# A change to a kernel

A Trainium2 kernel in raw Bass. Each change is traced through the code before it is run; then its result is given, and at the end why.

## The inputs

From the reference program:

~~~python
D_MODEL = 1024
BATCH = 1
SEQ = 256
DEPTH = 2
D_FF = 2816
CHUNK = 128
A_GROUPS = 8
A_GROUP_DIM = 128
A_WIDTH = A_GROUPS * A_GROUP_DIM
B_HEAD_DIM = 64
B_WIDTH = D_MODEL
B_HEADS = B_WIDTH // B_HEAD_DIM
DECAY_LORA = 64
AAA_LORA = 64
MV_LORA = 32
GATE_WIDTH = 2 * D_MODEL
SHIFT_WIDTH_FIRST = 3 * B_WIDTH + DECAY_LORA + AAA_LORA
SHIFT_WIDTH_REST = SHIFT_WIDTH_FIRST + MV_LORA
IN_WIDTH_FIRST = GATE_WIDTH + 2 * A_WIDTH + SHIFT_WIDTH_FIRST
IN_WIDTH_REST = GATE_WIDTH + 2 * A_WIDTH + SHIFT_WIDTH_REST
NORM_EPS = 1e-6
LN_EPS = 1e-5
GN_EPS = 64e-5
_first_inputs = first_inputs
_narrow_inputs = first_inputs
GRID_W = 64
CTX_LEN = 256
N_MIXERS = 3
HEAD_DIM = 64
ROPE_BASE = 10000.0
ROPE_PAIRS_PER_AXIS = HEAD_DIM // 4
Q_BLOCK = 128
NEG_INF = -1e30
DIFF_HEADS = D_MODEL // (2 * HEAD_DIM)
NA_HEADS = D_MODEL // HEAD_DIM
NA_KH_MAX = 8
NA_KW = 16
SWA_HEADS = D_MODEL // HEAD_DIM
SWA_KV_HEADS = SWA_HEADS // 4
SWA_WINDOW = 128
CONV_W = 3
def setup_inputs(seed=0):
    out = dict(first_inputs(seed))
    for name, value in second_inputs(seed + 1).items():
        if name != "x":
            out[name + "_2"] = value
    return out
def setup_inputs(seed=0):
    import zlib
    import numpy as np
    out = dict(_drawn_inputs(seed))
    spreads = {}
    factors = {'ada_b_2': 2.918,
     'norm_mix_2': 5.543,
     'ffn_conv_b_2': 7.887,
     'a_subln_2': 5.155,
     'b_rpb_2': 4.207}
    for name, (base, spread) in spreads.items():
        noise = np.random.default_rng([zlib.crc32(name.encode()), seed]).standard_normal(out[name].shape)
        drawn = base * np.exp(spread * noise) if base else spread * noise
        out[name] = __import__('jax').numpy.asarray(drawn.astype(out[name].dtype))
    for name, factor in factors.items():
        out[name] = (out[name] * factor).astype(out[name].dtype)
    return out
~~~

## The kernel

This version passes the check below. Parts that the changes do not touch are left out, as marked.

~~~python
from contextlib import ExitStack, contextmanager
import numpy as np
import concourse.bass as bass
from concourse import mybir
F32 = mybir.dt.float32
F32R = mybir.dt.float32r
ACT = mybir.ActivationFunctionType
ALU = mybir.AluOpType
AX = mybir.AxisListType
P = 128
D = 1024
T = 256
NT = T // P
# ... lines 14 to 16 left out
LORA = 64
MV = 32
CHUNK = 64
HEADS = 16
HD = 64
SHIFT = (3 * D + 2 * LORA, 3 * D + 2 * LORA + MV)
UNIT = 2048
RAW, SPLIT = 2, 4
# ... lines 25 to 37 left out
def constants():
    a = np.arange(P)
    row, col = a[:, None], a[None, :]
# ... lines 41 to 63 left out
    ar = (t // 64).astype(np.float32)[:, None] * inv
# ... lines 65 to 72 left out
V_W0, V_A0, V_KK, V_KA, V_RK, V_GNG, V_GNB, V_LNG, V_LNB, V_V0 = range(10)
V_FINAL, V_OUT = 20, 21
NVEC = V_OUT + 1
# ... lines 76 to 79 left out
NCOL = G_SUB + 1
def stream_plan():
    plan, at = {}, 0
# ... lines 83 to 95 left out
PLAN, NUNITS = stream_plan()
PB_END = [PLAN[f"gate_a{l}"][0] for l in range(2)]
# ... lines 98 to 100 left out
Q_PART, K_PART, V_PART = range(3)
# ... lines 102 to 112 left out
class Counts:
    def __init__(self, eng, sems):
        self.eng, self.sems = eng, sems
        self.base, self.local, self.i, self.per = {}, {}, None, {}
    def next(self, view, k=1):
        if self.i is None:
            self.base[view] = self.base.get(view, 0) + k
            return self.base[view]
        self.local[view] = self.local.get(view, 0) + k
        return self.i * self.per[view] + (self.base.get(view, 0) + self.local[view])
    @contextmanager
    def loop(self, n, per):
        with self.eng.Fori(0, n) as i:
            self.i, self.per, self.local = i, per, {}
            yield i
            assert self.local == per, (self.local, per)
# ... lines 129 to 135 stand in the diff
        top = nc.sbuf_base
        base = (top + 63) // 64 * 64
        place = {"at": base}
        def sb(name, shape, dt=F32, at=None):
            size = 4 * int(np.prod(shape[1:]))
            if at is None:
                at = place["at"]
                place["at"] += (size + 31) // 32 * 32
# ... lines 144 to 149 stand in the diff
        ADW = sb("ADW", [P, ADA_SLOTS, UNIT], at=ring)
        X = sb("X", [P, NT, D])
        HA_hi, HA_lo = sb("HA_hi", [P, KT, T], F32R), sb("HA_lo", [P, KT, T], F32R)
        K_ = sb("K_", [P, NCONST])
        COL = sb("COL", [P, NCOL])
        SS = sb("SS", [P, 32])
        RS = sb("RS", [P, 32])
        ST = sb("ST", [P, 64])
        RN = ST[:, 60:62]
        BN = sb("BN", [P, NT, HEADS])
        GAM = sb("GAM", [P, 32])
        MODC = sb("MODC", [P, 2, 4, KT, 2])
        MODS = sb("MODS", [P, 2, 2, KT, 2])
        CB = sb("CB", [P, KT, 32])
        GT = sb("GT", [P, 2, 2, 2, KT])
        arena = place["at"]
        KB = 1024
        def ar(name, kib, shape, dt=F32):
            return sb(name, shape, dt, at=arena + int(kib * KB))
# ... lines 169 to 171 left out
        BC = ar("BC", 64, [P, 2, D])
        TF = ar("TF", 72, [P, 2, 512])
        HB_hi, HB_lo = ar("HB_hi", 78, [P, KT, T], F32R), ar("HB_lo", 86, [P, KT, T], F32R)
        R, K, V = ar("R", 0, [P, NT, D]), ar("K", 8, [P, NT, D]), ar("V", 16, [P, NT, D])
        KK, AA = ar("KK", 24, [P, NT, D]), ar("AA", 32, [P, NT, D])
# ... lines 177 to 189 stand in the diff
        LG = ar("LG", 72, [P, 8, 256])
        XX, TM = ar("XX", 40, [P, 8, 2, CHUNK]), ar("TM", 44, [P, 8, CHUNK])
        PM, U = ar("PM", 46, [P, 2, 4, CHUNK]), ar("U", 48, [P, 2, 4, CHUNK])
# ... lines 193 to 198 left out
        QTX, QTC = ar("QTX", 8, [P, KT, T]), ar("QTC", 16, [P, KT, T])
# ... lines 200 to 203 left out
        SC = ar("SC", 0, [P, 2, 2, 512])
# ... lines 205 to 220 left out
        MM = ctx.enter_context(nc.psum_tensor("MM", [P, 2, 512], F32))
        M = [MM[:, i, :] for i in range(2)]
        A4 = [ACC[0][:, 0, :], ACC[0][:, 1, :], ACC[1][:, 0, :], ACC[1][:, 1, :]]
# ... lines 224 to 236 stand in the diff
                 "s_zero", "wst_land", "va_ready", "gelu_ready", "gate_ready", "const_land", "x_land",
                 "ctx_land", "cc_land", "cc_ready", "mod_stored", "lam_ready", "lam_exp",
                 "lam_land", "q_ready", "sc_ready", "max_ready", "prob_ready", "mix_ready", "at_ready",
# ... lines 240 to 242 left out
        sem = {n: ctx.enter_context(nc.semaphore(n)) for n in names}
        block = ctx.enter_context(nc.Block())
        def row(v):
            return vecs[v:v + 1, :].broadcast_to([P, D])
        def whole(t):
            return t[:, :, :].rearrange("p t n -> p (t n)")
        def heads(t):
            return t[:, :, :].rearrange("p t (h d) -> p (t h) d", d=HD)
        def shifted(l, n):
            if n == 0:
                return LOR[:, :, 0:SHIFT[l] - 3 * D], SHIFT[l] - 3 * D, 3 * D
            half = (n - 1) % 2
            return (R, K, V)[(n - 1) // 2][:, :, 512 * half:512 * half + 512], 512, 512 * (n - 1)
# ... lines 256 to 260 left out
        def place(n, at=0):
# ... lines 262 to 285 left out
        def _(eng):
            for u in range(RAW):
                eng.dma_start(raw[:, u, :], wstream[u]).then_inc(sem[f"land{u}"], 16)
            def stream(a, b):
                for u in range(a, a + a % RAW):
                    eng.wait_ge(sem["lo_ready"], u + 1 - RAW)
                    eng.dma_start(raw[:, u % RAW, :], wstream[u]).then_inc(sem[f"land{u % RAW}"], 16)
                with eng.Fori((a + 1) // RAW, b // RAW) as i:
                    for s in range(RAW):
                        eng.wait_ge(sem["lo_ready"], i * RAW + (s + 1 - RAW))
                        eng.dma_start(raw[:, s, :], wstream[bass.ds(i * RAW + s, 1), :, :]
                                      .rearrange("a p n -> p (a n)")).then_inc(sem[f"land{s}"], 16)
                for u in range(b // RAW * RAW, b):
                    eng.wait_ge(sem["lo_ready"], u + 1 - RAW)
                    eng.dma_start(raw[:, u % RAW, :], wstream[u]).then_inc(sem[f"land{u % RAW}"], 16)
            def modulation(l):
                for n in range(ADA_UNITS):
                    if n < ADA_SLOTS:
                        eng.wait_ge(sem["unit_done"], PB_END[l] - SPLIT + n // 2 + 1)
                    else:
                        eng.wait_ge(sem["ada_used"], ADA_UNITS * l + n + 1 - ADA_SLOTS)
                    eng.dma_start(ADW[:, ada_slot(l, n), :], wada[ADA_UNITS * l + n]) \
# ... lines 308 to 316 stand in the diff
        @block.tensor
        def _(pe):
            c = Counts(pe, sem)
            def phase():
                pe.drain().then_inc(sem["phase_done"], 1)
                pe.wait_ge(sem["phase_done"], c.next("phase_done", 4))
# ... lines 323 to 325 left out
            def unit_wide(h_hi, h_lo, part, width=512, tiles=NT, mid=None):
                pe.wait_ge(sem["lo_ready"], c.next("lo_ready"))
# ... lines 328 to 340 left out
            def block_wide(h_hi, h_lo, fresh=False, between=None, **k):
                pe.wait_ge(sem[f"acc_free{st['b'] % 2}"], c.next(f"acc_free{st['b'] % 2}"))
# ... lines 343 to 360 left out
            def down(mid=None):
                for n in range(2):
                    pe.wait_ge(sem[f"acc_free{(st['b'] + n) % 2}"], c.next(f"acc_free{(st['b'] + n) % 2}"))
                for j in range(FT // 2 - 2):
                    pe.wait_ge(sem["feat_ready"], c.next("feat_ready"))
                    pe.wait_ge(sem["lo_ready"], c.next("lo_ready"))
# ... lines 367 to 371 left out
                for j in (FT // 2 - 2, FT // 2 - 1):
                    pe.wait_ge(sem["feat_ready"], c.next("feat_ready"))
                    pe.wait_ge(sem["lo_ready"], c.next("lo_ready"))
# ... lines 375 to 394 left out
            def features(src, wait):
# ... lines 396 to 410 left out
            def row_rates(s, first=False):
# ... lines 412 to 415 left out
                last.then_inc(sem["rb_ready"], 1)
# ... lines 417 to 442 left out
            def mixer(l):
# ... lines 444 to 446 left out
                pe.wait_ge(sem["lora_tanh"], c.next("lora_tanh"))
# ... lines 448 to 451 left out
                if l:
                    for t in range(NT):
                        last = pe.transpose(bank[0:MV, T + P * t:T + P * t + P], LOR[:, t, P:P + MV], ident())
                last.then_inc(sem["tp_ready"], 1)
                st["tp"] += 1
# ... lines 457 to 463 stand in the diff
                        for n in range(2):
                            last = mm(ACC[st["b"] % 2][:, n, :], LORT[:, part, P * t:P * t + P],
                                      w[:, 512 * n:512 * n + 512], start=True, stop=True)
                        last.then_inc(sem["acc_ready"], 1)
                        st["b"] += 1
                def sums(t, tri):
                    if tri == C_TRIX:
                        pe.wait_ge(sem["sig_ready"], c.next("sig_ready"))
                    pe.wait_ge(sem[f"acc_free{st['b'] % 2}"], c.next(f"acc_free{st['b'] % 2}"))
                    for n in range(2):
                        last = mm(ACC[st["b"] % 2][:, n, :], K_[:, tri:tri + P], T1[:, t, 512 * n:512 * n + 512],
# ... lines 475 to 487 stand in the diff
                mod_units(l, 4, 6)
                sums(1, C_TRIX)
                for t in range(NT):
                    for q in range(KT):
                        last = mm(M[0][:, 4 * q + 2 * t:4 * q + 2 * t + 2], T1[:, t, P * q:P * q + P],
                                  K_[:, C_CHUNK:C_CHUNK + 2], start=True, stop=True)
                last.then_inc(sem["gam_ready"], 1)
                mod_units(l, 6, 8)
# ... lines 496 to 503 left out
                if l:
                    pe.transpose(M[0][0:CHUNK, 0:P], GT[:, :, :, :, :].rearrange("p l w s k -> p (l w s k)"),
                                 ident()).then_inc(sem["gt_ready"], 1)
# ... lines 507 to 510 left out
                for t in range(NT):
                    pe.wait_ge(sem[f"acc_free{st['b'] % 2}"], c.next(f"acc_free{st['b'] % 2}"))
# ... lines 513 to 515 left out
                    last.then_inc(sem["acc_ready"], 1)
# ... lines 517 to 528 left out
            def mod_units(l, a, b):
                for n in range(a, b):
                    group, k = divmod(n, 8)
                    bank = MOD_BANK[group]
                    pe.wait_ge(sem[f"ada_land{n % ADA_SLOTS}"], c.next(f"ada_land{n % ADA_SLOTS}", 16))
                    for j in range(4):
                        last = mm(bank[32 * j:32 * j + 32, :], CB[:, k, :],
                                  ADW[:, ada_slot(l, n), 512 * j:512 * j + 512], start=k == 0, stop=k == 7)
                    last.then_inc(sem["ada_used"], 1)
            def mod_sums(l, group):
                pe.wait_ge(sem["ada_copied"], 3 * l + group + 1)
# ... lines 540 to 544 left out
                last.then_inc(sem["ada_sum"], 1)
            def wkv_parallel(l, g, t):
# ... lines 547 to 572 left out
                for h in range(2):
                    pe.wait_ge(sem["xt_ready"], c.next("xt_ready"))
                    for n in range(4):
                        for tok in CHUNKS:
                            last = mm(TP[h][tok, CHUNK * n:CHUNK * n + CHUNK], XX[tok, 4 * h + n, 1, :],
# ... lines 578 to 583 stand in the diff
                            mm((M, Y_)[a][n % 2][side(ch, n), place(n)], LG[tok, n, P + CHUNK * a:P + CHUNK * a + CHUNK],
                               V[tok, t, head(g, n)], start=n < 2, stop=False)
                for j in range(1, 6):
# ... lines 587 to 778 left out
        class Side:
# ... lines 780 to 793 left out
            def pair(self):
                self.b += 1
                return ACC[(self.b - 1) % 2]
# ... lines 797 to 799 left out
            def acc_free(self):
                return sem[f"acc_free{(self.b - 1) % 2}"]
# ... lines 802 to 814 left out
        def _(act):
            e = Side(act)
            c = e.c
            def phase():
                act.drain().then_inc(sem["phase_done"], 1)
                act.wait_ge(sem["phase_done"], c.next("phase_done", 4))
# ... lines 821 to 826 left out
                    act.activation(w_hi[:, s, :], unit, ACT.Copy).then_inc(sem["hi_ready"], 1)
# ... lines 828 to 832 left out
                last.then_inc(sem["ss_ready"], 1)
                root(2)
            def root(n, dst=None, at=0):
                act.wait_ge(sem["rs_pre"], c.next("rs_pre"))
# ... lines 837 to 849 left out
                last.then_inc(sem["ss_ready"], 1)
# ... lines 851 to 858 left out
                last.then_inc(sem["ss_ready"], 1)
# ... lines 860 to 909 left out
            def evacuate(dst, name, func=ACT.Identity, width=512, ahead=2):
# ... lines 911 to 915 left out
                act.drain().then_inc(e.acc_free(), 1)
                split(ahead)
            def cols(t, j):
                return t[:, :, 512 * j:512 * j + 512]
            def mod_copy(l, group):
                act.wait_ge(sem["ada_used"], ADA_UNITS * l + 8 * group + 8)
                act.activation(ADAS[:, group % 2, :], MOD_BANK[group][:, :], ACT.Copy).then_inc(sem["ada_copied"], 1)
            def wkv(l, n):
# ... lines 924 to 933 left out
                for j in range(1, 6):
# ... lines 935 to 943 left out
                    if n >= 2 and j in (2, 3):
                        act.wait_ge(sem["ada_used"], ADA_UNITS * l + 16 + 4 * (n - 2) + 2 * (j - 1))
# ... lines 946 to 952 left out
            def mixer(l):
# ... lines 954 to 957 left out
                if l == 0:
# ... lines 959 to 963 left out
                    act.activation(CB[:, :, :].rearrange("p k (s n) -> p k s n", s=2),
                                   CC[:, :].rearrange("p (k s) -> p k s", s=2).unsqueeze(3).broadcast_to([P, KT, 2, 16]),
                                   ACT.Copy).then_inc(sem["cc_ready"], 1)
                evacuate(cols(R, 1), "p_ready")
                act.wait_ge(sem["mix_done"], c.next("mix_done"))
                act.activation(LOR[:, :, 0:LORA], LOR[:, :, 0:LORA], ACT.Tanh).then_inc(sem["lora_tanh"], 1)
# ... lines 970 to 975 stand in the diff
                    last = act.activation(LORT[rows, part, :], bank[rows, 0:T], ACT.Copy)
                if l:
                    last = act.activation(LORT[0:MV, 2, :], bank[0:MV, T:2 * T], ACT.Copy)
                last.then_inc(sem["lora_tr"], 1)
# ... lines 980 to 994 stand in the diff
                        act.wait_ge(sem["acc_ready"], c.next("acc_ready"))
                        acc = e.pair()
                        for sign in signs:
                            if n >= 2:
                                act.wait_ge(sem["exp_used"], c.next("exp_used"))
                            act.activation(EX[:, n % 2, :], acc[:, :, :].rearrange("p t n -> p (t n)"), ACT.Exp,
                                           scale=sign).then_inc(sem["exp_ready"], 1)
                            n += 1
                        act.drain().then_inc(e.acc_free(), 1)
# ... lines 1004 to 1037 left out
            def project(l):
# ... lines 1039 to 1046 left out
                for j, (s, part, half) in enumerate(projections(l)):
                    if part == V_PART:
# ... lines 1049 to 1051 left out
                        act.drain().then_inc(e.acc_free(), 1)
# ... lines 1053 to 1066 left out
            def take_turned(s, part, groups):
                for g in groups:
                    act.wait_ge(sem["tp_ready"], c.next("tp_ready"))
                    bank = e.bank()
                    dst = (QTC if s else QTX)[:, 2 * g:2 * g + 2, :] if part == Q_PART else \
# ... lines 1072 to 1086 left out
            def exps(n, nk, biased):
                st0 = 8 * (n % 2)
                for hb in range(2):
                    if biased or hb == 0:
                        act.wait_ge(sem["max_ready"], c.next("max_ready"))
                    src = SC[:, n % 2, hb, :] if biased else A4[2 * (n % 2) + hb][:, 0:nk * P]
# ... lines 1093 to 1104 left out
                        act.drain().then_inc(sem["ss_ready"], 1)
# ... lines 1106 to 1158 left out
            def conv_ffn(l, s):
# ... lines 1160 to 1165 left out
                    act.wait_ge(sem["cw_land"], c.next("cw_land", 16))
                def up(b):
                    act.wait_ge(sem["unit_done"], e.reached())
                    acc = e.pair()
                    act.activation(US[:, b % 2, :, :], acc[:, :, :], ACT.Copy).then_inc(sem["u_copy"], 1)
                    act.drain().then_inc(e.acc_free(), 1)
# ... lines 1172 to 1184 left out
                def hidden(b, dst):
                    act.wait_ge(sem["hv_ready"], c.next("hv_ready"))
                    act.activation(dst, HV[:, b % 2, :, :], ACT.Copy).then_inc(sem["hi_feat"], 1)
# ... lines 1188 to 1231 left out
        def _(dve):
            e = Side(dve)
            c = e.c
            def phase():
                dve.drain().then_inc(sem["phase_done"], 1)
                dve.wait_ge(sem["phase_done"], c.next("phase_done", 4))
            def split(n):
                for _ in range(min(n, NUNITS - e.u)):
                    (unit, _), s = arrival(e.u), e.u % SPLIT
                    dve.wait_ge(sem["hi_ready"], c.next("hi_ready"))
                    dve.tensor_tensor(w_lo[:, s, :], unit, w_hi[:, s, :].bitcast(F32),
                                      ALU.subtract).then_inc(sem["lo_ready"], 1)
                    e.u += 1
            tt, ts, stt = dve.tensor_tensor, dve.tensor_scalar, dve.scalar_tensor_tensor
            vec = {"n": 0}
            def vector():
                s = vec["n"] % 2
# ... lines 1249 to 1254 stand in the diff
                return v.unsqueeze(1).broadcast_to([P, NT, D])
            def per_head(v, n, d):
                return v.unsqueeze(2).broadcast_to([P, n, d])
            def rates(n, width=1.0, eps=0.0, floor=None, at=0):
                rs, ss = RS[:, at:at + n], SS[:, at:at + n]
                if floor is None:
                    ts(rs, ss, 1.0 / width, eps, ALU.mult, ALU.add)
                else:
                    ts(rs, ss, floor, None, ALU.max)
                dve.drain()
                dve.reciprocal(rs, rs).then_inc(sem["rs_pre"], 1)
            def feature_lo(dst, dst_hi, gain=None):
# ... lines 1267 to 1269 left out
                if gain is None:
                    tt(dst, bank, dst_hi.bitcast(F32), ALU.subtract).then_inc(sem["feat_ready"], 1)
                else:
                    stt(dst, bank, gain, dst_hi.bitcast(F32), ALU.mult, ALU.subtract).then_inc(sem["feat_ready"], 1)
# ... lines 1274 to 1300 left out
            def raw_features(gain, residual=None):
# ... lines 1302 to 1307 left out
                dve.wait_ge(sem["ss_ready"], c.next("ss_ready"))
                rates(2, D, NORM_EPS)
                dve.wait_ge(sem["rs_ready"], c.next("rs_ready"))
            def swiglu(gain, residual=None, last=False):
# ... lines 1312 to 1314 left out
                def hidden(b):
# ... lines 1316 to 1322 left out
                    dve.drain().then_inc(e.acc_free(), 1)
# ... lines 1324 to 1345 left out
            def ffn_residual(n):
# ... lines 1347 to 1352 left out
                stt(x, acc[:, :, :], 0.5, x, ALU.mult, ALU.add).then_inc(e.acc_free(), 1)
                dve.drain().then_inc(sem["x_half"], 1)
            def mixer_residual(n):
                x = cols(X, n)
                dve.wait_ge(sem["unit_done"], e.reached())
                acc = e.pair()
                tt(x, acc[:, :, :], x, ALU.add).then_inc(e.acc_free(), 1)
                dve.drain().then_inc(sem["x_half"], 1)
                if n == 0:
                    split(2)
# ... lines 1363 to 1408 stand in the diff
                    dve.wait_ge(sem["exp_ready"], c.next("exp_ready"))
                    n += 1
                    return EX[:, (n - 1) % 2, :]
                for t in range(NT):
# ... lines 1413 to 1418 stand in the diff
                    w = factor()
                    tt(AA[:, t, :], AA[:, t, :], w, ALU.mult)
# ... lines 1421 to 1435 stand in the diff
                dve.wait_ge(sem["ada_sum"], 3 * l + group + 1)
                sums = (M[1] if group == 0 else MOD_BANK[group])[:, 32 * group:32 * group + 32] \
                    .rearrange("p (f j s) -> p f j s", f=4, j=4)
                for m in (2 * group, 2 * group + 1):
                    at = G_ADA + 48 * l + 8 * m
                    bias = COL[:, at:at + 8].rearrange("p (a f) -> p f a", f=4).unsqueeze(3).broadcast_to([P, 4, 2, 2])
                    if m in (2, 5):
                        dst = GT[:, l, m // 3, :, :].rearrange("p s (a f) -> p f a s", f=4)
                    else:
                        dst = MODC[:, l, (0, 1, None, 2, 3)[m], :, :].rearrange("p (a f) s -> p f a s", f=4)
                    tt(dst, sums[:, :, 2 * (m % 2):2 * (m % 2) + 2, :], bias, ALU.add)
                dve.drain()
                if group != 1:
                    w = group // 2
                    gain = (G_NMIX, G_NFFN)[w] + 8 * l
# ... lines 1451 to 1456 stand in the diff
                    dve.drain().then_inc(sem["s_zero"], 1)
                for h in range(2):
# ... lines 1459 to 1494 left out
            def group_norm():
# ... lines 1496 to 1512 left out
                dve.drain().then_inc(sem["bc_free"], 1)
                pass_block()
                v = vector()
                tt(R[:, :, :], R[:, :, :], both(v), ALU.add)
                dve.drain().then_inc(sem["bc_free"], 1)
                dve.wait_ge(sem["bonus_ready"], c.next("bonus_ready"))
                tt(whole(R), whole(R), whole(SQ), ALU.add)
                dve.drain().then_inc(sem["gn_done"], 1)
# ... lines 1521 to 1527 stand in the diff
                    if n < 5:
# ... lines 1529 to 1546 stand in the diff
                mod_columns(l, 0)
                phase()
                for g in range(2):
# ... lines 1550 to 1553 left out
                phase()
                group_norm()
                if l:
                    dve.wait_ge(sem["gt_ready"], c.next("gt_ready"))
                    dve.tensor_copy(GTT[:, :], M[0][0:CHUNK, 0:P]).then_inc(sem["gt_copied"], 1)
# ... lines 1559 to 1570 left out
                dve.wait_ge(sem["ss_ready"], c.next("ss_ready"))
# ... lines 1572 to 1577 left out
                dve.drain().then_inc(sem["bc_free"], 1)
                v = vector()
                tt(VA[:, :, :], VA[:, :, :], both(v), ALU.add)
                dve.drain().then_inc(sem["bc_free"], 1)
# ... lines 1582 to 1585 left out
                for t in range(NT):
                    dve.wait_ge(sem["acc_ready"], c.next("acc_ready"))
# ... lines 1588 to 1590 left out
                    dve.drain().then_inc(e.acc_free(), 1)
# ... lines 1592 to 1597 left out
                for j in range(2):
                    dve.wait_ge(sem["unit_done"], e.reached())
                    acc = e.pair()
                    tt(cols(MERG, j), acc[:, :, :], cols(GATE_B, j), ALU.mult).then_inc(e.acc_free(), 1)
# ... lines 1602 to 1604 left out
                for j in range(2):
                    dve.wait_ge(sem["unit_done"], e.reached())
                    acc = e.pair()
                    tt(cols(SQ, j), acc[:, :, :], cols(GATE_A, j), ALU.mult).then_inc(e.acc_free(), 1)
# ... lines 1609 to 1618 left out
                dve.wait_ge(sem["ss_ready"], c.next("ss_ready"))
# ... lines 1620 to 1624 left out
                dve.wait_ge(sem["ss_ready"], c.next("ss_ready"))
# ... lines 1626 to 1633 left out
                    dve.wait_ge(sem["rb_ready"], c.next("rb_ready"))
# ... lines 1635 to 1648 left out
            def rotate(acc, j):
                for t in range(NT):
                    src = acc[:, t, :]
# ... lines 1652 to 1715 left out
                    dve.wait_ge(sem["ss_ready"], c.next("ss_ready"))
# ... lines 1717 to 1756 left out
                    dve.drain().then_inc(sem["bc_free"], 1)
# ... lines 1758 to 1762 left out
            def attend():
                def peak(n):
                    st0 = 8 * (n % 2)
                    for hb in range(2):
                        dve.wait_ge(sem["sc_ready"], c.next("sc_ready"))
                        src = A4[2 * (n % 2) + hb]
# ... lines 1769 to 1799 left out
                dve.drain().then_inc(sem["bc_free"], 1)
# ... lines 1801 to 1814 left out
            def conv_ffn(l, s, src):
# ... lines 1816 to 1873 left out
                dve.drain().then_inc(sem["bc_free"], 1)
# ... lines 1875 to 1891 left out
            dve.drain().then_inc(sem["bc_free"], 1)
            dve.wait_ge(sem["rope_land"], c.next("rope_land", 16))
# ... lines 1894 to 1908 left out
        def _(pool):
            c = Counts(pool, sem)
            def phase():
                pool.drain().then_inc(sem["phase_done"], 1)
                pool.wait_ge(sem["phase_done"], c.next("phase_done", 4))
            n_vec = {"n": 0}
            def vector(src):
                s = n_vec["n"] % 2
                n_vec["n"] += 1
# ... lines 1918 to 1923 stand in the diff
                    dst = PREV[:, n % 2, :, 0:w]
                    pool.wait_ge(sem["p_ready"], c.next("p_ready"))
                    if n >= 2:
                        pool.wait_ge(sem["mix_done"], 7 * l + n - 1)
                    pool.dma_start(dst[1:113], src[0:112]).then_inc(sem[f"shift{n % 2}"], 16)
                    pool.dma_start(dst[113:128], src[112:127]).then_inc(sem[f"shift{n % 2}"], 16)
# ... lines 1930 to 1964 stand in the diff
                pool.tensor_tensor(heads(SQ), heads(V), BN[:, :, :].rearrange("p t h -> p (t h)").unsqueeze(2)
                                   .broadcast_to([P, 32, HD]), ALU.mult).then_inc(sem["bonus_ready"], 1)
                vector(row(10 * l + V_LNG))
                vector(row(10 * l + V_LNB))
                if l:
                    pool.wait_ge(sem["gt_copied"], c.next("gt_copied"))
# ... lines 1971 to 1979 left out
            def attend_pair():
# ... lines 1981 to 1983 left out
                pool.dma_start(CW[:, :, :], convw[0]).then_inc(sem["cw_land"], 16)
# ... lines 1985 to 1995 left out
            pool.dma_start(X[:, :, :], x_in.rearrange("a (t p) d -> p (a t) d", p=P)).then_inc(sem["x_land"], 16)
            pool.dma_start(K_[:, :], consts).then_inc(sem["const_land"], 16)
            pool.dma_start(COL[:, :], cols).then_inc(sem["const_land"], 16)
            pool.dma_start(LAMB[:, :, :], lam).then_inc(sem["lam_land"], 16)
            pool.dma_start(CC_IN[:, :], cc).then_inc(sem["cc_land"], 16)
# ... lines 2001 to 2004 left out
            pool.dma_start(XC[:, :, :], ctx_in.rearrange("a (t p) d -> p (a t) d", p=P)).then_inc(sem["ctx_land"], 16)
            pool.dma_start(ROPE[:, :, :, :], rope).then_inc(sem["rope_land"], 16)
# ... lines 2007 to 2012 left out
            pool.dma_start(CW[:, :, :], convw[1]).then_inc(sem["cw_land"], 16)
# ... lines 2014 to 2027 left out
def _stream(i):
# ... lines 2029 to 2038 left out
    qkv, up, down = i["a_wqkv_2"][0], _units(_paired(i["ffn_up_2"][0])), _units_down(i["ffn_down_2"][0])
# ... lines 2040 to 2050 left out
def kernel(**inputs):
# ... lines 2052 to 2054 left out
    vecs = np.zeros((NVEC, D), np.float32)
    cols = np.zeros((P, NCOL), np.float32)
    for l in range(2):
# ... lines 2058 to 2060 left out
        for at, name in ((G_FFN1, "ffn1_norm"), (G_MIX, "mix_norm"), (G_FFN2, "ffn2_norm"), (G_NMIX, "norm_mix_2"),
                         (G_NFFN, "norm_ffn_2")):
            cols[:, at + 8 * l:at + 8 * l + 8] = _by_feature(i[name][l])
        cols[:, G_BS + 8 * l:G_BS + 8 * l + 8] = i["sgu_b_s"][l].T
    cols[:, G_SUB] = i["a_subln_2"][0]
    vecs[V_V0] = i["rwkv_v0"][0]
    vecs[V_FINAL], vecs[V_OUT] = i["final_norm"], i["norm_out_2"]
    for l in range(2):
# ... lines 2069 to 2080 stand in the diff
        "cc": np.stack([i["c_2"][0], i["c_ctx_2"]]).reshape(2, KT, P).transpose(2, 1, 0).reshape(P, 2 * KT),
        "lam": i["a_lambda_2"],
        "toe": i["b_rpb_2"][0][:, 4:11][:, :, near].reshape(HEADS // 2, 2, 7, 64, 64).transpose(0, 3, 1, 2, 4), "rope": rope_constants(),
# ... lines 2084 to 2087 left out
    for name, a in arrays.items():
        arrays[name] = a = np.ascontiguousarray(a)
        args[name] = nc.dram_tensor(name, a.shape, mybir.dt.from_np(a.dtype), kind="ExternalInput").ap()
    args["lam"] = args["lam"].broadcast_to([P, 4, HD])
    args["out"] = nc.dram_tensor("out", (1, T, D), F32, kind="ExternalOutput").ap()
    args["mod_scr"] = nc.dram_tensor("mod_scr", (2, 2, 2, D), F32, kind="Internal").ap()
    args["vfirst_scr"] = nc.dram_tensor("vfirst_scr", (P, NT, D), F32, kind="Internal").ap()
# ... lines 2095 to 2097 left out
~~~

## The check

Each version is built for the chip and then run in the instruction-level simulator with its race detector on. The run must end, and the outputs must be finite and agree with the reference within bounds. A version can fail by a data race, a semaphore race, a deadlock, NaN or inf, wrong values, a read of memory that it has not written, or a refusal by the build. The simulator fills memory that was never written with NaN and refuses most reads of bytes that still belong to an earlier tile.

## Change 1, to the kernel above

~~~diff
--- before.py
+++ after.py
@@ -129,7 +129,7 @@
             self.i = None
         for view, k in per.items():
             self.base[view] = self.base.get(view, 0) + n * k
-def build(nc, wstream, wada, vecs, cols, consts, x_in, ctx_in, mus, lora_wa, lora_v, wst, convw, cc, lam,
+def build(nc, wstream, wada, vecs, cols, consts, x_in, ctx_in, mus, lora, lort, wst, convw, cc, lam,
           toe, rope, window, out, mod_scr, vfirst_scr):
     ctx = ExitStack()
     with ctx:
@@ -144,6 +144,7 @@
             assert at + size <= nc.sbuf_usable_end, (name, at + size)
             return nc.alloc_sbuf_tensor_at(name, list(shape), dt, offset=at)
         raw = sb("raw", [P, RAW, UNIT])
+        VSIG, VF = (sb(n, [P, NT, D], at=base + 4 * UNIT * k) for k, n in enumerate(("VSIG", "VF")))
         ring = place["at"]
         w_hi = sb("w_hi", [P, SPLIT, UNIT], F32R)
         w_lo = sb("w_lo", [P, SPLIT, UNIT], F32R)
@@ -177,13 +178,13 @@
         T1, T2 = ar("T1", 40, [P, NT, D]), ar("T2", 48, [P, NT, D])
         LOR = ar("LOR", 48, [P, NT, 160])
         LORT = ar("LORT", 50, [P, 3, T])
-        W2A2, V2 = ar("W2A2", 56, [P, D]), ar("V2", 60, [P, D])
+        WA = ar("WA", 56, [P, 2, D])
         MU = ar("MU", 72, [P, SHIFT[1]])
         PREV = ar("PREV", 85, [P, 2, NT, 512])
         DIF = ar("DIF", 40, [P, NT, 512])
-        VF = ar("VF", 72, [P, NT, D])
         ADAS = ar("ADAS", 89, [P, 2, 512])
-        A0, EX = ar("A0", 60, [P, D]), ar("EX", 56, [P, 2, D])
+        EX = ar("EX", 56, [P, 2, D])
+        BP = ar("BP", 72, [P, NT, D])
         GTT = ar("GTT", 77, [CHUNK, P])
         CC_IN, CC = ar("CC_IN", 93, [P, 2 * KT]), ar("CC", 93.5, [P, 2 * KT])
         ABT = ar("ABT", 64, [P, 4, 4, P])
@@ -224,13 +225,13 @@
         MOD_BANK = (TP[0], A4[0], A4[1])
         Y_ = A4[2:4]
         names = ["land0", "land1", "ada_land0", "ada_land1", "ada_land2", "ada_land3",
-                 "ada_land4", "ada_land5", "ada_land6", "ada_land7", "ada_used", "ada_copied", "ada_sum", "gt_ready", "gt_copied", "bc0", "bc1", "a0_land", "hi_ready", "lo_ready",
+                 "ada_land4", "ada_land5", "ada_land6", "ada_land7", "ada_used", "ada_copied", "ada_sum", "gt_ready", "gt_copied", "bc0", "bc1", "kk_ready", "k_ready", "kk_summed", "bp_ready", "v_ready", "hi_ready", "lo_ready",
                  "unit_done", "acc_ready", "acc_free0", "acc_free1", "tp_ready", "tp_free0", "tp_free1",
                  "tf_ready", "hi_feat", "feat_ready", "xn_ready", "ss_ready", "rs_ready", "sil_ready",
                  "hid_ready", "bc_free", "phase_done", "p_ready", "mix_done", "shift0", "shift1", "zero_ready",
-                 "mu_land", "lora_tanh", "lora_tr", "pre_ready", "sig_ready", "vsig_ready", "asig_ready",
+                 "mu_land", "lora_tanh", "lora_tr", "sig_ready", "vsig_ready", "asig_ready",
                  "gn_done", "r_done", "bonus_ready", "merge_done", "res_ready", "x_half", "diag_ready", "norm_ready",
-                 "rb_ready", "rs_pre", "v_final", "cw_land", "rope_land", "exp_ready",
+                 "rb_ready", "rs_pre", "cw_land", "rope_land", "exp_ready",
                  "exp_used", "param_land", "v_stored", "vf_land", "gam_ready", "turned_ready", "abt_ready",
                  "gram_ready", "lg_ready", "xt_ready", "t_ready", "tm_ready", "u_ready", "x_ready", "pp_ready",
                  "pm_even", "pm_odd", "uu_ready", "u_copied", "s_ready", "y_ready", "s_done", "y_done",
@@ -308,9 +309,10 @@
                         .then_inc(sem[f"ada_land{n % ADA_SLOTS}"], 16)
             stream(RAW, PB_END[0] + RAW)
             modulation(0)
-            stream(PB_END[0] + RAW, PB_END[1] + RAW)
+            stream(PB_END[0] + RAW, PB_END[1])
             modulation(1)
-            stream(PB_END[1] + RAW, NUNITS)
+            eng.wait_ge(sem["v_ready"], 1)
+            stream(PB_END[1], NUNITS)
             eng.wait_ge(sem["out_ready"], 1)
             eng.dma_start(out.rearrange("a (t p) d -> p (a t) d", p=P), XN[:, :, :]).then_inc(sem["out_land"], 16)
             eng.wait_ge(sem["out_land"], 16)
@@ -457,7 +459,7 @@
                 for j in range(3):
                     block_wide(HA_hi, HA_lo)
                 pe.wait_ge(sem["lora_tr"], c.next("lora_tr"))
-                pe.wait_ge(sem["param_land"], c.next("param_land", 16 * (1 + l)))
+                pe.wait_ge(sem["param_land"], c.next("param_land", 32))
                 def up(w, part):
                     for t in range(NT):
                         pe.wait_ge(sem[f"acc_free{st['b'] % 2}"], c.next(f"acc_free{st['b'] % 2}"))
@@ -475,13 +477,13 @@
                                   start=True, stop=True)
                     last.then_inc(sem["acc_ready"], 1)
                     st["b"] += 1
-                if l:
-                    up(V2, 2)
-                up(W2A2, 0)
+                up(WA[:, 1, :], 1)
                 if l == 0:
                     pe.wait_ge(sem["cc_ready"], c.next("cc_ready"))
+                up(WA[:, 0, :], 0)
                 mod_units(l, 0, 2)
-                up(W2A2, 1)
+                if l:
+                    up(WA[:, 1, :], 2)
                 mod_units(l, 2, 4)
                 sums(0, C_TRIX)
                 sums(0, C_TRI)
@@ -578,6 +580,8 @@
                                       K_[tok, C_ID64:C_ID64 + CHUNK], start=True, stop=True)
                     last.then_inc(sem["u_ready"], 1)
                 pe.wait_ge(sem["lg_ready"], c.next("lg_ready"))
+                if l and (g, t) == (0, 0):
+                    pe.wait_ge(sem["v_ready"], c.next("v_ready"))
                 for a in range(2):
                     for n in range(8):
                         for ch, tok in enumerate(CHUNKS):
@@ -970,6 +974,7 @@
                 c.next("mix_done", 6)
                 evacuate(cols(K, 0), "p_ready")
                 act.wait_ge(sem["tp_ready"], c.next("tp_ready"))
+                act.wait_ge(sem["param_land"], c.next("param_land", 32))
                 bank = e.bank()
                 for part in range(2):
                     rows = slice(LORA * part, LORA * part + LORA)
@@ -980,15 +985,24 @@
                 act.drain().then_inc(e.tp_free(), 1)
                 evacuate(cols(K, 1), "p_ready")
                 evacuate(cols(V, 0), "p_ready", ahead=0)
+                act.wait_ge(sem["kk_ready"], c.next("kk_ready"))
+                act.activation(whole(AA), whole(KK), ACT.Square).then_inc(sem["ss_ready"], 1)
                 evacuate(cols(V, 1), "p_ready", ahead=0)
+                def sigmoid(dst, name):
+                    for t in range(NT):
+                        act.wait_ge(sem["acc_ready"], c.next("acc_ready"))
+                        acc = e.pair()
+                        act.activation(dst[:, t, :], acc[:, :, :].rearrange("p t n -> p (t n)"), ACT.Sigmoid) \
+                            .then_inc(sem[name], 1)
+                        act.drain().then_inc(e.acc_free(), 1)
+                act.wait_ge(sem["kk_summed"], c.next("kk_summed"))
+                sigmoid(AA, "asig_ready")
+                act.wait_ge(sem["mix_done"], 7 * l + 6)
+                sigmoid(T1, "sig_ready")
+                if l:
+                    act.wait_ge(sem["lo_ready"], PB_END[l])
+                    sigmoid(VSIG, "vsig_ready")
                 root(32)
-                act.wait_ge(sem["mix_done"], 7 * l + 6)
-                for src, name in ([(AA, "vsig_ready")] if l else []) + [(T1, "sig_ready"), (AA, "asig_ready")]:
-                    for t in range(NT):
-                        act.wait_ge(sem["pre_ready"], c.next("pre_ready"))
-                        act.activation(src[:, t, :], src[:, t, :], ACT.Sigmoid).then_inc(sem[name], 1)
-                        c.next("acc_ready")
-                        e.b += 1
                 n = 0
                 for t in range(NT):
                     for signs in ((1.0,), (1.0, -1.0)):
@@ -1249,6 +1263,9 @@
                 vec["n"] += 1
                 dve.wait_ge(sem[f"bc{s}"], c.next(f"bc{s}", 16))
                 return BC[:, s, :]
+            def skip_vector():
+                c.next(f"bc{vec['n'] % 2}", 16)
+                vec["n"] += 1
             def cols(t, j):
                 return t[:, :, 512 * j:512 * j + 512]
             def both(v):
@@ -1363,46 +1380,24 @@
             def to_feat(v):
                 return v.rearrange("p t n -> p (t n)")
             def prepare(l):
-                def add_rows(dst, v):
-                    for t in range(NT):
-                        dve.wait_ge(sem["acc_ready"], c.next("acc_ready"))
-                        acc = e.pair()
-                        tt(dst[:, t, :], to_feat(acc[:, :, :]), v, ALU.add).then_inc(sem["pre_ready"], 1)
-                        dve.drain().then_inc(e.acc_free(), 1)
-                    dve.drain()
-                if l:
-                    add_rows(AA, vector())
-                    dve.drain().then_inc(sem["bc_free"], 1)
-                else:
-                    dve.drain().then_inc(sem["v_final"], 1)
-                add_rows(T1, vector())
-                dve.drain().then_inc(sem["bc_free"], 1)
-                if l:
-                    dve.wait_ge(sem["vf_land"], c.next("vf_land", 16))
-                    dve.wait_ge(sem["vsig_ready"], c.next("vsig_ready", 2))
-                    tt(whole(VF), whole(VF), whole(V), ALU.subtract)
-                    dve.drain()
-                    tt(whole(VF), whole(VF), whole(AA), ALU.mult)
-                    dve.drain()
-                    tt(whole(V), whole(V), whole(VF), ALU.add)
-                dve.wait_ge(sem["a0_land"], c.next("a0_land", 16))
-                add_rows(AA, A0[:, :])
+                for _ in range(4 + 2 * l):
+                    c.next("acc_ready")
+                    e.b += 1
+                dve.tensor_reduce(SS[:, :], heads(AA), AX.X, ALU.add)
+                dve.drain().then_inc(sem["kk_summed"], 1)
+                rates(32, floor=1e-24)
                 v = vector()
                 dve.wait_ge(sem["asig_ready"], c.next("asig_ready", 2))
                 stt(T2[:, :, :], AA[:, :, :], -1.0, both(v), ALU.add, ALU.mult)
                 dve.drain().then_inc(sem["bc_free"], 1)
-                stt(whole(K), whole(T2), 1.0, whole(K), ALU.add, ALU.mult)
+                stt(whole(K), whole(T2), 1.0, whole(K), ALU.add, ALU.mult).then_inc(sem["k_ready"], 1)
                 dve.wait_ge(sem["rs_ready"], c.next("rs_ready"))
                 tt(heads(KK), heads(KK), per_head(RS[:, :], 32, HD), ALU.mult)
-                v = vector()
                 dve.drain()
-                tt(T2[:, :, :], R[:, :, :], both(v), ALU.mult)
-                dve.drain().then_inc(sem["bc_free"], 1)
                 tt(whole(AA), whole(AA), whole(KK), ALU.mult)
-                tt(whole(T2), whole(T2), whole(K), ALU.mult)
                 dve.drain()
-                dve.tensor_reduce(BN[:, :, :].rearrange("p t h -> p (t h)"), heads(T2), AX.X, ALU.add)
-                dve.drain()
+                shift_mix(l, 6)
+                skip_vector()
                 n = 0
                 def factor():
                     nonlocal n
@@ -1413,6 +1408,8 @@
                     w = factor()
                     stt(KK[:, t, :], KK[:, t, :], -1.0, w, ALU.mult, ALU.mult).then_inc(sem["exp_used"], 1)
                     w = factor()
+                    if t == 0:
+                        dve.wait_ge(sem["bp_ready"], c.next("bp_ready"))
                     last = tt(R[:, t, :], R[:, t, :], w, ALU.mult)
                     if t == 0:
                         last.then_inc(sem["exp_used"], 1)
@@ -1421,15 +1418,20 @@
                     last = tt(K[:, t, :], K[:, t, :], w, ALU.mult)
                     if t == 0:
                         last.then_inc(sem["exp_used"], 1)
+            def shift_mix(l, n):
+                p_, w, mu = shifted(l, n)
+                prev, dif = PREV[:, n % 2, :, 0:w], PREV[:, 1, :, :] if n == 6 else DIF[:, :, 0:w]
+                dve.wait_ge(sem[f"shift{n % 2}"], c.next(f"shift{n % 2}", 48))
+                tt(dif, prev, p_, ALU.subtract)
+                dve.drain()
+                tt(dif, dif, MU[:, mu:mu + w].unsqueeze(1).broadcast_to([P, NT, w]), ALU.mult)
+                dve.drain()
+                tt(p_, p_, dif, ALU.add)
+                dve.drain().then_inc(sem["mix_done"], 1)
             def unit_keys():
                 v = vector()
-                tt(KK[:, :, :], K[:, :, :], both(v), ALU.mult)
+                tt(KK[:, :, :], K[:, :, :], both(v), ALU.mult).then_inc(sem["kk_ready"], 1)
                 dve.drain().then_inc(sem["bc_free"], 1)
-                tt(whole(AA), whole(KK), whole(KK), ALU.mult)
-                dve.drain()
-                dve.tensor_reduce(SS[:, :], heads(AA), AX.X, ALU.add)
-                dve.drain()
-                rates(32, floor=1e-24)
             def mask(col, n, width=P):
                 return K_[:, col:col + width].unsqueeze(1).broadcast_to([P, n, width])
             def mod_columns(l, group):
@@ -1451,6 +1453,8 @@
                     stt(MODS[:, l, w, :, :], MODC[:, l, 2 * w + 1, :, :], 1.0, per_head(COL[:, gain:gain + 8], KT, 2),
                         ALU.add, ALU.mult)
             def wkv(g, t):
+                if (g, t) == (0, 0):
+                    dve.tensor_reduce(BN[:, :, :].rearrange("p t h -> p (t h)"), heads(BP), AX.X, ALU.add)
                 if t == 0:
                     dve.drain()
                     dve.memset(S[:, :, :], 0.0)
@@ -1521,7 +1525,6 @@
                 dve.drain().then_inc(sem["r_done"], 1)
             def mixer(l):
                 raw_features(G_MIX + 8 * l, ffn_residual)
-                dve.memset(LORT[:, :, :], 0.0)
                 dve.wait_ge(sem["mu_land"], c.next("mu_land", 16))
                 for n in range(7):
                     e.skip(2, 1)
@@ -1529,18 +1532,12 @@
                         split(2)
                     if l == 0 and n == 2:
                         lam_factor()
-                    if n == 6:
+                    if n == 5:
                         unit_keys()
-                    p_, w, mu = shifted(l, n)
-                    prev, dif = PREV[:, n % 2, :, 0:w], DIF[:, :, 0:w]
-                    dve.wait_ge(sem[f"shift{n % 2}"], c.next(f"shift{n % 2}", 48))
-                    tt(dif, prev, p_, ALU.subtract)
-                    dve.drain()
-                    tt(dif, dif, MU[:, mu:mu + w].unsqueeze(1).broadcast_to([P, NT, w]), ALU.mult)
-                    dve.drain()
-                    tt(p_, p_, dif, ALU.add)
-                    dve.drain().then_inc(sem["mix_done"], 1)
+                    if n < 6:
+                        shift_mix(l, n)
                 e.skip_turns(1)
+                dve.wait_ge(sem["ss_ready"], c.next("ss_ready"))
                 prepare(l)
                 e.b += 4
                 c.next("acc_ready", 4)
@@ -1918,6 +1915,7 @@
                 if n_vec["n"] > 2:
                     pool.wait_ge(sem["bc_free"], c.next("bc_free"))
                 pool.dma_start(BC[:, s, :], src).then_inc(sem[f"bc{s}"], 16)
+                return s, c.next(f"bc{s}", 16)
             def shifts(l):
                 for n in range(7):
                     src, w, _ = shifted(l, n)
@@ -1930,35 +1928,44 @@
                     pool.dma_start(dst[0:1, 1, :], src[127:128, 0, :]).then_inc(sem[f"shift{n % 2}"], 16)
             def mixer(l):
                 pool.wait_ge(sem["feat_ready"], 46 * l + 15 + 4)
-                pool.wait_ge(sem["ss_ready"], 4 * l + 2)
+                pool.wait_ge(sem["ss_ready"], 5 * l + 2)
                 pool.memset(PREV[0:1, :, 0, :], 0.0).then_inc(sem["zero_ready"], 1)
                 pool.wait_ge(sem["zero_ready"], c.next("zero_ready"))
                 pool.dma_start(MU[:, 0:SHIFT[l]], mus[l:l + 1, 0:SHIFT[l]].broadcast_to([P, SHIFT[l]])) \
                     .then_inc(sem["mu_land"], 16)
-                pool.dma_start(W2A2[:, :], lora_wa[l]).then_inc(sem["param_land"], 16)
+                pool.dma_start(LORT[:, :, :], lort).then_inc(sem["param_land"], 16)
+                pool.dma_start(WA[:, :, :], lora[l]).then_inc(sem["param_land"], 16)
+                vector(row(10 * l + V_KK))
+                vector(row(10 * l + V_KA))
+                shifts(l)
+                s, landed = vector(row(10 * l + V_RK))
                 if l:
-                    pool.dma_start(V2[:, :], lora_v).then_inc(sem["param_land"], 16)
-                for v in [V_KK] + ([V_V0] if l else [V_W0]):
-                    vector(row(v if v == V_V0 else 10 * l + v))
-                if not l:
-                    pool.dma_start(A0[:, :], row(10 * l + V_A0)).then_inc(sem["a0_land"], 16)
-                shifts(l)
-                if l:
-                    vector(row(10 * l + V_W0))
+                    pool.wait_ge(sem["lo_ready"], PB_END[l])
+                    pool.dma_start(VF[:, :, :], vfirst_scr).then_inc(sem["vf_land"], 16)
+                pool.wait_ge(sem["mix_done"], 7 * l + 5)
+                pool.wait_ge(sem[f"bc{s}"], landed)
+                pool.tensor_tensor(BP[:, :, :], R[:, :, :], BC[:, s, :].unsqueeze(1).broadcast_to([P, NT, D]), ALU.mult) \
+                    .then_inc(sem["bc_free"], 1)
+                pool.drain()
+                pool.wait_ge(sem["k_ready"], c.next("k_ready"))
+                pool.tensor_tensor(whole(BP), whole(BP), whole(K), ALU.mult).then_inc(sem["bp_ready"], 1)
                 pool.wait_ge(sem["mix_done"], c.next("mix_done", 7))
                 if l:
-                    pool.dma_start(VF[:, :, :], vfirst_scr).then_inc(sem["vf_land"], 16)
-                    pool.wait_ge(sem["pre_ready"], 6)
-                    pool.dma_start(A0[:, :], row(10 * l + V_A0)).then_inc(sem["a0_land"], 16)
-                for v in (V_KA, V_RK):
-                    vector(row(10 * l + v))
-                if not l:
-                    pool.wait_ge(sem["v_final"], c.next("v_final"))
+                    pool.drain().then_inc(sem["phase_done"], 1)
+                    c.next("phase_done", 4)
+                    pool.wait_ge(sem["vf_land"], c.next("vf_land", 16))
+                    pool.tensor_tensor(whole(VF), whole(VF), whole(V), ALU.subtract)
+                    pool.drain()
+                    pool.wait_ge(sem["vsig_ready"], c.next("vsig_ready", 2))
+                    pool.tensor_tensor(whole(VF), whole(VF), whole(VSIG), ALU.mult)
+                    pool.drain()
+                    pool.tensor_tensor(whole(V), whole(V), whole(VF), ALU.add).then_inc(sem["v_ready"], 1)
+                else:
                     pool.dma_start(vfirst_scr, V[:, :, :]).then_inc(sem["v_stored"], 16)
+                    phase()
+                phase()
                 if not l:
                     pool.wait_ge(sem["v_stored"], c.next("v_stored", 16))
-                phase()
-                phase()
                 pool.dma_start(WST[:, :, :], wst[l]).then_inc(sem["wst_land"], 16)
                 vector(row(10 * l + V_GNG))
                 vector(row(10 * l + V_GNB))
@@ -2069,12 +2076,18 @@
         cols[:, G_ADA + 48 * l:G_ADA + 48 * l + 48] = _by_feature(i["ada_b_2"][l])
     mus = np.zeros((2, SHIFT[1]), np.float32)
     mus[0, :SHIFT[0]], mus[1] = i["mu_first"], i["mu_rest"][0]
+    lora, lort = np.zeros((2, P, 2, D), np.float32), np.zeros((P, 3, T), np.float32)
+    for l in range(2):
+        lora[l, 0:LORA, 0], lora[l, LORA, 0] = i["rwkv_w2"][l], i["rwkv_w0"][l]
+        lora[l, LORA:P, 1], lora[l, MV, 1] = i["rwkv_a2"][l], i["rwkv_a0"][l]
+    lora[1, 0:MV, 1], lora[1, MV + 1, 1] = i["rwkv_v2"][0], i["rwkv_v0"][0]
+    lort[LORA, 0] = lort[MV, 1] = lort[MV + 1, 2] = 1.0
     col = np.arange(64)
     near = np.clip(col[None, :] - col[:, None], -15, 15) + 15
     arrays = {
         "wstream": _stream(i), "wada": np.concatenate([_units_wide(i["ada_w_2"][l]) for l in range(2)]), "vecs": vecs, "cols": cols, "consts": constants(),
         "x_in": i["x"], "ctx_in": i["ctx_2"], "mus": mus,
-        "lora_wa": np.concatenate([i["rwkv_w2"], i["rwkv_a2"]], axis=1), "lora_v": np.pad(i["rwkv_v2"][0], ((0, P - MV), (0, 0))),
+        "lora": lora, "lort": lort,
         "wst": i["sgu_w_s"].transpose(0, 3, 1, 2),
         "convw": np.stack([np.stack([_by_feature(i["ffn_conv_2"][l, t]) for t in range(3)]
                                     + [_by_feature(i["ffn_conv_b_2"][l])], axis=1) for l in range(2)]),
~~~

### Trace

1. Hunks in order.
   - Signature and inputs: `lora`, `lort` replace `lora_wa`, `lora_v`.
   - `VSIG`, `VF` are laid over `raw`.
   - `WA` (arena 56) replaces `W2A2`, `V2` and `A0`. `BP` is at 72. `EX` stays at 56.
   - Semaphores: `kk_ready`, `k_ready`, `kk_summed`, `bp_ready`, `v_ready` are added. `a0_land`, `pre_ready`, `v_final` are dropped.
   - Sync queue: the second stream ends at `PB_END[1]`, and the rest waits for `v_ready`.
   - PE: the `up` order becomes part 1, part 0, then part 2. A `v_ready` wait is added in `wkv_parallel`.
   - ACT: `Square` into `AA`, then sigmoids straight from PSUM in the order AA, T1, VSIG.
   - DVE: `add_rows` is gone, `shift_mix(l, 6)` moves into `prepare`, the bonus product moves to Pool, and the `LORT` memset is removed.
   - Pool: DMA of `LORT` and `WA`, the `BP` product, the V blend, and changed phase handling.
   - Host: bias rows are put inside `lora`, with ones in `lort`.

2. `VSIG` and `VF`. `raw` is 2·2048·4 = 16384 bytes at `base`. VSIG covers 0..8191 (slot 0) and VF covers 8192..16383 (slot 1). Do units still live there? The queue stops at `stream(PB_END[0] + RAW, PB_END[1])`. ACT waits `lo_ready >= PB_END[l]` before VSIG, and Pool waits the same before the VF load. DVE's split reads the unit last, after `hi_ready`, and increments `lo_ready`. The following stream waits `v_ready`, which rides on the last blend. Closed.

3. Can the queue deadlock on `v_ready`? `modulation(1)` goes first and needs at most `ada_used` 24+24-8 = 40 (taking 24 units), which needs PE progress into the wkv part. PE there waits for `v_ready`, and that comes from Pool and ACT. Neither needs a unit past `PB_END[1]` as far as the printed lines show, because `ADW` shares the ring with `w_hi` and `w_lo`. No cycle is visible.

4. Bias folding. Part 1 has data in rows 64..127 and a one in row 32. `WA[:,1]` row 32 is a0 and rows 64..127 are a2. Its rows 0..31 (v2) and 33 (v0) meet zeros. Part 2 has data in rows 0..31 and a one in row 33, giving v2 and v0, while row 32 and rows 64..127 meet zeros. Part 0 has data in rows 0..63 and a one in row 64, giving w2 and w0. The values are right. ACT waits `param_land` 32 before writing LORT, and PE waits 32 too; the two DMAs give 32 per layer.

5. `BP` at 72..80 lies over `MU` (72..84.6). Pool writes BP after `mix_done >= 7l+5`. Mixes 0..4 used MU columns 0..2047 (exactly 8 KiB, 72..80) and 3072 upward. Mixes 5 and 6 use columns 2048..3071, at 80..84. No byte is shared after that point. For mix 6, `dif` is `PREV[:,1]` and `prev` is `PREV[:,0]`, which are disjoint, and mix 5 on the same engine is finished with a drain. Closed.

6. Keys. `unit_keys` at n==5 follows mixes 3 and 4, so K is whole. ACT squares after `kk_ready`, DVE reduces after `ss_ready`, and ACT's sigmoid into AA waits `kk_summed`. The chain holds. T1 (40..48) is written after `mix_done` 7l+6, past the last use of DIF (40..44).

7. Counters. DVE skips 4+2l accumulators. PE issues two `up` groups of two tiles at l=0 and three at l=1, so 4 and 6. These agree. ACT consumes in the same order, AA, T1, VSIG.

8. What does the new `up` order do to LORT's lifetime? LORT is at 50 with 3·256·4 = 3072 bytes, so 50..53. `T2` is at 48 with 8192 bytes, so 48..56. T2 therefore covers all of LORT. T2's writer is DVE: `dve.wait_ge(sem["asig_ready"], c.next("asig_ready", 2))`, then `stt(T2[:, :, :], AA[:, :, :], -1.0, both(v), ...)`. In the old order part 1 was the last `up`, so `asig_ready` implied that every LORT read was done. Now part 1 is the first.

9. First trip, l=0. PE runs `up(WA[:, 1, :], 1)` for t=0 and 1, then `up(WA[:, 0, :], 0)`, which reads `LORT[:, 0, ...]` at 50..51. The t=1 tile of that second `up` waits for the accumulator slot of part 1, t=1. ACT frees it with `act.drain().then_inc(e.acc_free(), 1)`, which stands after the activation that gives `asig_ready` its second increment. So DVE is released to write T2 before, or beside, PE's read of LORT part 0 for t=1.

10. Does another wait hold DVE back? Before that `stt`, DVE waits on `ss_ready`, on the `bc` landing of KA, and on `asig_ready`. None of these comes after `up(..., 0)`. `sig_ready` is awaited by PE in `sums`, and DVE does not wait on it there. `rs_ready` is awaited only later. Engines are ordered only through semaphores, so the DVE write and PE read of bytes 50..51 KiB are unordered.

11. At l=1 it is worse. `up(WA[:, 1, :], 2)` comes after `mod_units(l, 0, 2)`, which waits for ADA landings, and reads `LORT[:, 2, ...]` at 52..53. DVE may have written T2 t=1 there by then, which would also give a wrong v gate.

12. Phase count, l=1. Pool does `pool.drain().then_inc(sem["phase_done"], 1)` without a wait, then the blend, then `phase()`, which increments again. Does anything order that second increment after DVE's or ACT's first arrival? Pool needs only `vf_land`, `vsig_ready` and `mix_done` 7, while DVE still has the factors and `mod_columns(l, 0)` to do. Two Pool increments plus two others could meet the threshold of four. This is a possible semaphore race, in the second layer.

13. `bc_free` now has Pool and DVE as incrementers. The next waiting `vector` (GNG) stands after a phase, so both have landed. EX (56..64) over WA is written after PE's `sums`, which follow all `up` calls. Closed.

14. Weighing. The T2 write over LORT while PE still reads it is unordered in layer 0, on every schedule, before anything in layer 1. The phase count comes later and depends on how it is judged. The forecast is a data race on SBUF between DVE's `stt(T2...)` and PE's `up(WA[:, 0, :], 0)`.

Verdict before the run: it fails with a data race (chance of passing: 4 in 100).

### Result

The version read memory that it had not written, or went out of bounds.

~~~text
RuntimeError: Attempt to read data for sbuf tensor LORT_85 (id: 42) accessed memory that's potentially conflicting with
  - T2_83 (line 145, 
~~~

## Trying a fix

Steps 8 to 11 hold: the message, cut after `T2_83 (line 145,`, reports a read of `LORT_85` (id 42) conflicting with `T2_83`. DVE must wait for the last `up` of each layer; waiting keeps the layout. Step 12's uncounted Pool arrival needs its first phase wait after the blend.

~~~diff
--- before.py
+++ after.py
@@ -1389,4 +1389,5 @@
                 v = vector()
                 dve.wait_ge(sem["asig_ready"], c.next("asig_ready", 2))
+                dve.wait_ge(sem["vsig_ready" if l else "sig_ready"], 2)
                 stt(T2[:, :, :], AA[:, :, :], -1.0, both(v), ALU.add, ALU.mult)
                 dve.drain().then_inc(sem["bc_free"], 1)
@@ -1953,5 +1954,5 @@
                 if l:
                     pool.drain().then_inc(sem["phase_done"], 1)
-                    c.next("phase_done", 4)
+                    met = c.next("phase_done", 4)
                     pool.wait_ge(sem["vf_land"], c.next("vf_land", 16))
                     pool.tensor_tensor(whole(VF), whole(VF), whole(V), ALU.subtract)
@@ -1961,4 +1962,5 @@
                     pool.drain()
                     pool.tensor_tensor(whole(V), whole(V), whole(VF), ALU.add).then_inc(sem["v_ready"], 1)
+                    pool.wait_ge(sem["phase_done"], met)
                 else:
                     pool.dma_start(vfirst_scr, V[:, :, :]).then_inc(sem["v_stored"], 16)
~~~

The second `sig_ready` in layer 0 and the second `vsig_ready` in layer 1 follow PE's last read of `LORT`, so `T2` is written afterwards. ACT's sigmoids need nothing that DVE issues later, so no cycle appears. Pool's second arrival now follows the first four, and `v_ready` precedes its wait, so PE is not blocked. The remaining risk is a hidden overlap in left-out lines, such as `ADAS` over `PREV`. Chance of passing: 77 in 100.

The patched version passed the check.

The run confirms the two edits together: the refused read of `LORT` is gone and no second failure shows. The phase wait was not tested alone, so the run does not prove that it was needed, and the patched version was not run on a chip. The patch cures the fault. It gives up an overlap: `T2`, `K` and Pool's second `BP` product now wait for the `T1` sigmoids, in the second layer also for the `VSIG` ones. Issuing part 1 last on PE, with ACT's order to match, should mend it too.

## Why change 1 failed

The deciding rule is the check's own: most reads of bytes that still belong to an earlier tile are refused, this read of `LORT` among them. The old kernel was protected because part 1 ran last, so that two counts of `asig_ready` meant that every read of `LORT` in the layer was done.

A chip could be harmed too (not run): the Trainium skill's overview, "Trainium Architecture — The Big Picture", says that engines run in parallel and synchronize only through semaphores, so PE could multiply `T2` values as LoRA activations.

For `phase_done`, an increment that a wait for at least a count did not count is safe only when it is ordered after that wait or after the increments counted. Pool's second arrival in layer 1 had neither order.

The trace in hindsight. Steps 8 to 11 found the cause. Step 14 forecast the wrong kind of failure: it named "a data race on SBUF" without asking which detector speaks first when the two accesses use differently named, overlapping allocations. The printed check says that most reads of bytes still belonging to an earlier tile are refused, and that rule fits a read of `LORT` after `T2` has been written over it, so the refused read should have been weighed against the data race.

Step 14 also placed the meeting in layer 0. The message names no layer.

Step 12's second fault stands by the code, but no run reported it. Pool arrives twice on `phase_done` with the value of `c.next("phase_done", 4)` discarded, so two Pool counts can stand in for a missing engine. The patched version does not have it: it keeps that value as `met` and waits for it before `phase()`.

To carry over. When producer groups are reordered, check every buffer overlaid on their shared operand: where the groups are compute and the increment rides on a group's last compute instruction, as here, it proves that the reads of that group and of the compute groups issued before it on the same engine are finished, and says nothing of groups issued after it. Where the overlaid buffers have different names, weigh this check's refusal of a read of another tile's bytes before forecasting a data race.
